# A change to a kernel

A Trainium2 kernel in raw Bass. Each change is traced through the code before it is run; then its result is given, and at the end why.

## The inputs

From the reference program:

~~~python
D_MODEL = 1024
BATCH = 1
SEQ = 512
DEPTH = 1
CHUNK = 64
Q_BLOCK = 128
HEAD_DIM = 64
N_DIFF_HEADS = 4
N_SB_HEADS = 8
DIFF_WIDTH = N_DIFF_HEADS * 2 * HEAD_DIM
SB_WIDTH = N_SB_HEADS * HEAD_DIM
MIX_WIDTH = DIFF_WIDTH + SB_WIDTH
IN_WIDTH = 3 * MIX_WIDTH
D_FF = 4 * D_MODEL
ROPE_THETA = 10000.0
NORM_EPS = 1e-6
N_MOD = 6
DEPTH_2 = 2
N_MIXERS = 2
EXPAND = 2
D_INNER = EXPAND * D_MODEL
CONV_WIDTH = 31
CONV_IN_PROJ = 3 * D_INNER
RET_HEADS = 4
RET_QK_DIM = D_MODEL // RET_HEADS
RET_V_DIM = D_INNER // RET_HEADS
RET_IN_PROJ = 2 * RET_HEADS * RET_QK_DIM + 2 * D_INNER
CHUNK_2 = 128
ROPE_BASE = 10000.0
EPS = 1e-6
N_CONV_LAYERS = (DEPTH_2 + 1) // 2
N_RET_LAYERS = DEPTH_2 // 2
_first_inputs = second_inputs
_narrow_inputs = second_inputs
M_HEADS = 8
M_DQK = 64
M_DV = 128
M_QK = M_HEADS * M_DQK
M_V = M_HEADS * M_DV
M_CONV = 4
S_HEADDIM = 64
S_INNER = D_MODEL
S_HEADS = S_INNER // S_HEADDIM
S_GROUPS = 4
S_STATE = 128
S_CONV = 4
D_FF_3 = 2752
FFN_CONV = 3
def setup_inputs(seed=0):
    out = dict(first_inputs(seed))
    for name, value in second_inputs(seed + 1).items():
        if name != "x":
            out[name + "_2"] = value
    for name, value in third_inputs(seed + 2).items():
        if name != "x":
            out[name + "_3"] = value
    return out
def setup_inputs(seed=0):
    import zlib
    import numpy as np
    out = dict(_drawn_inputs(seed))
    spreads = {}
    factors = {'mix_norm_g': 3.235, 'lambda_q1': 5.858, 'lambda_k2': 8.0, 'diff_subln_g': 4.43}
    for name, (base, spread) in spreads.items():
        noise = np.random.default_rng([zlib.crc32(name.encode()), seed]).standard_normal(out[name].shape)
        drawn = base * np.exp(spread * noise) if base else spread * noise
        out[name] = __import__('jax').numpy.asarray(drawn.astype(out[name].dtype))
    for name, factor in factors.items():
        out[name] = (out[name] * factor).astype(out[name].dtype)
    return out
~~~

## The kernel

This version passes the check below. Parts that the changes do not touch are left out, as marked.

~~~python
import math
from contextlib import ExitStack, contextmanager
import concourse.bass as bass
import numpy as np
from concourse import mybir
F32 = mybir.dt.float32
F32R = mybir.dt.float32r
I32 = mybir.dt.int32
ALU = mybir.AluOpType
ACT = mybir.ActivationFunctionType
AX_X = mybir.AxisListType.X
ds = bass.ds
P = 128
S = 512
# ... lines 15 to 23 left out
CONV_K = 31
# ... lines 25 to 31 left out
CONST_SQ = ["ident", "ones", "rot", "diff_mask", "strict", "strict_neg", "neg_upper", "neg_ones", "causal_neg"]
EXP_AND_LOG = "natural_log_exp_and_others"
def constants():
# ... lines 35 to 44 left out
    sq = {
        "ident": np.eye(P, dtype=f),
# ... lines 47 to 82 left out
def col(st, name, c, rows=P):
# ... lines 84 to 139 left out
def apart(nc, name, *parts):
    steps = []
    for n, part in enumerate(parts):
        before = meeting(nc, f"{name}{n}")
# ... lines 144 to 165 left out
def load_parts(nc, st, t):
# ... lines 167 to 174 left out
    moves, r, st.col0 = [], 0, {}
# ... lines 176 to 178 left out
        st.col0[name] = r
# ... lines 180 to 221 left out
    def _(act):
# ... lines 223 to 230 left out
        for c in range(KC):
            act.wait_ge(xt_turned, c + 1)
            act.activation(st.X[:, c, :], st.PS[:, c % 4, :], ACT.Copy).then_inc(x_out, 1)
    def small_loads(sp):
        sp.dma_start(st.squares[:, 2:, :].rearrange("p s n -> p (s n)"), t["squares"][:, 2 * P:]).then_inc(others_in, 16)
        for n, name in enumerate(("lambda_q1", "lambda_k1", "lambda_q2", "lambda_k2")):
            sp.dma_start(lam[:, n, :], t[name].to_broadcast([P, 64])).then_inc(lam_in, 16)
    @beside_weights.scalar
    def _(act):
# ... lines 240 to 242 left out
        for n, (name, h) in enumerate((("m_i_bias_3", M_HEADS), ("m_f_bias_3", M_HEADS),
# ... lines 244 to 254 left out
    def _(pe):
        pe.wait_ge(squares_in, 16)
        pe.wait_ge(x_in, 16)
        for c in range(KC):
            if c >= 4:
                pe.wait_ge(x_out, c - 3)
            for b in range(NB):
                mm = pe.transpose(st.PS[:, c % 4, b * P:(b + 1) * P], xt[:, b, c * P:(c + 1) * P], st.ident)
            mm.then_inc(xt_turned, 1)
        pe.wait_ge(first_rows_in, 16 * len(first_moves))
        pe.transpose(st.PS[:, 7, 0:P], rows[:, 0, :], st.ident).then_inc(turned, 1)
# ... lines 266 to 271 left out
    def _(pe):
        pe.wait_ge(rows_in, 16 * len(other_moves))
        for s in range(1, 8):
            mm = pe.transpose(st.PS[:, 4 + (s - 1) // 4, (s - 1) % 4 * P:(s - 1) % 4 * P + used[s]],
                              rows[0:used[s], s, :], st.ident[0:used[s], 0:used[s]])
        mm.then_inc(turned, 1)
    @columns.scalar
    def _(act):
        act.wait_ge(turned, 2)
        act.activation(st.params[:, P:5 * P], st.PS[:, 4, :], ACT.Copy)
        act.activation(st.params[:, 5 * P:n_rows], st.PS[:, 5, 0:tail_rows], ACT.Copy).then_inc(params_out, 1)
# ... lines 283 to 290 left out
    def _(dve):
        dve.wait_ge(others_in, 16)
        for k, name in enumerate(("ident", "causal_neg", "strict_neg")):
# ... lines 294 to 307 left out
def modulation_parts(nc, st, t, c_act, first_turned, norm_sum):
# ... lines 309 to 311 left out
    N, BY_PE = 4, (2, 5)
# ... lines 313 to 320 left out
    sums = st.A[:, 24:24 + len(by_dve), :].rearrange("p c (h n) -> p (c h) n", h=2)
# ... lines 322 to 326 left out
    def load(sp, slot, s, turn, c0):
        sp.wait_ge(free[s], turn + 1)
        sp.sem_inc(asked, 1)
        sp.dma_start(slot, w[:, :, ds(c0, TW)]).then_inc(landed[s], 16)
# ... lines 331 to 346 left out
    def _(pe):
        column = lambda n, b: st.PS[:, 6, 2 * n + b:2 * n + b + 1]
        def add_up(k):
            pe.wait_ge(added, k + 1)
            for b in range(2):
                for odd in range(2):
                    mm = pe.matmul(column(by_dve[k], b), sums[:, 2 * k + odd, b * P:(b + 1) * P],
                                   st.ones[:, 0:1], start=(odd == 0), stop=(odd == 1))
# ... lines 355 to 374 left out
    def accumulate(dve, tile, even, odd):
        for k in range(KC):
            a = odd if k % 2 else even
# ... lines 378 to 384 left out
    def _(dve):
        dve.wait_ge(c_act, 1)
        for k, n in enumerate(by_dve):
            dve.wait_ge(landed[n % N], 16 * (n // N) + 16)
            accumulate(dve, SLOT(n % N), sums[:, 2 * k, :], sums[:, 2 * k + 1, :])
# ... lines 390 to 406 left out
    def _(dve):
        dve.drain()
        with dve.Fori(0, later // N) as i:
            for s in range(N):
                dve.wait_ge(landed[s], i * 16 + 16 * (rounds + 1))
                even = later_sums[:, ds(i * N + s, 1), :]
                accumulate(dve, LATER_SLOT(s)[:, :, :], even.rearrange("p a n -> p (a n)"), odd_sum)
                dve.drain().then_inc(free[s], 1)
                dve.tensor_tensor(even.rearrange("p a n -> p (a n)"), even.rearrange("p a n -> p (a n)"), odd_sum, ALU.add)
# ... lines 416 to 437 left out
def norm_part(nc, st, name, src, width, eps, gain, shift=None, out=None, split=None, centre=False,
# ... lines 439 to 468 left out
    def _(act):
# ... lines 470 to 482 left out
        def hi(c):
# ... lines 484 to 487 left out
            else:
                act.activation(split[0][c], y[c], ACT.Copy).then_inc(hi_in, 1)
# ... lines 490 to 526 left out
def first_norm_parts(nc, st, src, eps, gain, shift, hi, lo, scratch, eps_in):
    ctx = ExitStack()
    squared, added, rstd_in, scaled, hi_in, lo_in = sems(nc, ctx, "n1", "squared added rstd scaled hi lo")
    sums, apply = Part(ctx), Part(ExitStack())
# ... lines 531 to 535 left out
    @sums.scalar
# ... lines 537 to 566 left out
    return sums, apply, norm_sum, lambda k: (lo_in, k + 1)
class EarlyNorm:
    def __init__(self, nc, st, name, src_seg, eps, gain, split, shift=None, inner=None, scratch=19):
        self.nc, self.st, self.src, self.eps, self.gain, self.split = nc, st, src_seg, eps, gain, split
# ... lines 571 to 587 left out
        self.sums = [st.PS[:, 6 + k, :] for k in range(n)]
        self.rstd = st.PS[:, 6, :]
        self.scales = [1.0] if not inner else [None, 1.0]
        src_seg.after = self.after_tile
# ... lines 592 to 602 left out
    def scalar(self, act):
        st, X = self.st, self.st.X
        def squares(c):
# ... lines 606 to 610 left out
            for k, out in enumerate(self.halves_of_squares(c)):
# ... lines 612 to 614 left out
        def raw(c):
            act.activation(self.RH[c], X[:, c, :], ACT.Copy, scale=self.gain[c]).then_inc(self.raw_hi, 1)
# ... lines 617 to 629 left out
        else:
            act.activation(self.acc[0], self.sums[0], ACT.Ln, bias=st.eps_col(self.eps))
# ... lines 632 to 636 left out
        for c in range(8):
# ... lines 638 to 641 left out
            else:
                act.activation(self.split[0][c], y, ACT.Copy).then_inc(self.hi_in, 1)
        for c in range(8 * bool(self.inner)):
            act.activation(X[:, c, :], X[:, c, :], ACT.Copy, scale=self.inner[3][c]).then_inc(self.gained, 1)
# ... lines 646 to 649 left out
    def after_tile(self, dve, i, p):
        for c in (4 * i + 2 * p, 4 * i + 2 * p + 1):
            if c >= 6:
                continue
# ... lines 654 to 660 left out
    def vector(self, dve):
        st, X = self.st, self.st.X
# ... lines 663 to 665 left out
        if self.inner:
            e = self.inner[1]
            dve.wait_ge(self.total, self.last_total)
            dve.tensor_scalar(self.sq[1][0], self.sums[1], e, None, ALU.add)
            dve.tensor_scalar(self.acc[1], self.sums[1], e, None, ALU.add).then_inc(self.mixed, 1)
            dve.drain()
            dve.scalar_tensor_tensor(self.acc[0], self.sq[1][0], self.eps, self.sums[0],
# ... lines 673 to 686 left out
    def tensor_shift(self, pe, wh, wl):
# ... lines 688 to 690 left out
        for b in range(2):
            for k in range(KC):
                for n, w in enumerate((wh, wl)):
# ... lines 694 to 696 left out
    def tensor_sums(self, pe):
        pe.wait_ge(self.added, 5)
        pe.wait_ge(self.squared, 8)
        for out, a, q in zip(self.sums, self.acc, self.sq):
            for n, x in enumerate((a, q[0], q[1])):
# ... lines 702 to 704 left out
        st = self.st
# ... lines 706 to 721 left out
class CentredNorm:
    EARLY, HALF = 6, 2
    def __init__(self, nc, st, name, src_seg, eps, gain, bias, split=None, pre=None, scratch=None):
        self.st, self.src, self.gain, self.bias, self.split, self.pre = st, src_seg, gain, bias, split, pre
# ... lines 726 to 736 left out
        spare = lambda k: scratch[:, k, :]
# ... lines 738 to 745 left out
        src_seg.after = self.after_tile
# ... lines 747 to 759 left out
    def after_tile(self, dve, i, p):
        X = self.st.X
        for c in (4 * i + 2 * p, 4 * i + 2 * p + 1):
            if not 1 <= c < self.EARLY:
                continue
# ... lines 765 to 785 left out
        pe.matmul(self.SUMSQ, self.st.ones, self.sq[c], start=(c == 0 and not self.pre),
                  stop=(c == KC - 1)).then_inc(self.summed, 1)
# ... lines 788 to 806 left out
    def scalar(self, act):
        st, X = self.st, self.st.X
# ... lines 809 to 811 left out
        def own(c):
# ... lines 813 to 817 left out
            act.activation(X[:, c, :], X[:, c, :], ACT.Copy, scale=self.pre[0][c]).then_inc(self.gained, 1)
# ... lines 819 to 824 left out
        act.activation(self.pivot, self.TOTAL, ACT.Copy, scale=1.0 / (self.EARLY * P)).then_inc(self.pivot_in, 1)
# ... lines 826 to 833 left out
        act.activation(self.offset, self.rest, ACT.Copy).then_inc(self.offset_kept, 1)
# ... lines 835 to 893 left out
def split_part(nc, st, name, src, hi, lo):
# ... lines 895 to 899 left out
    def _(act):
        act.wait_ge(made, 1)
        for c in range(len(src)):
            act.activation(hi[c], src[c], ACT.Copy).then_inc(hi_in, 1)
# ... lines 904 to 917 left out
class Seg:
    def __init__(self, w, rhs, rounds, phases, stride=2 * TW, mode="features", row0=0, rows=D, width=TW, ready=None, pieces=None):
# ... lines 920 to 930 left out
        for p, ph in enumerate(phases):
# ... lines 932 to 939 left out
    def posted_at(self, i, p):
        at = [q for q, ph in enumerate(self.phases) if ph.dve]
        return i * len(at) + (self.post0 + at.index(p) + 1)
    def staged_at(self, i, p):
        at = [q for q, ph in enumerate(self.phases) if ph.stages]
        return i * len(at) + (self.stage0 + at.index(p) + 1)
    def made_at(self, i, p):
        at = [q for q, ph in enumerate(self.phases) if ph.halves]
# ... lines 948 to 956 left out
    def all_ready(self, _):
        return self.posted, self.posted_at(self.rounds - 1, max(q for q, ph in enumerate(self.phases) if ph.dve))
# ... lines 959 to 987 left out
def keep_busy(pe, st, bank, n):
    for _ in range(n):
        pe.matmul(bank[:, 0:P], st.ones, st.ident, start=True, stop=True)
# ... lines 991 to 994 left out
def weights_part(st, ctx, weight_sems, steps):
# ... lines 996 to 999 left out
    for g in steps:
        if isinstance(g, Part):
            continue
# ... lines 1003 to 1020 left out
        before = sum((g.base + q) % 2 == slot for q in range(p))
# ... lines 1022 to 1032 left out
    def among_products(pe, g, j, ks):
# ... lines 1034 to 1043 left out
        for k in ks:
            for b, m in blocks:
                for n, (w, x) in enumerate(((wh, hi), (wh, lo), (wl, hi))):
# ... lines 1047 to 1071 left out
    def _(sp):
        def seg(g):
            full, rem = divmod(g.rows, P)
            body = g.w[g.row0:g.row0 + full * P, :].rearrange("(k p) n -> p k n", p=P)
            for t, turn, slot, i, p in seg_tiles(sp, g):
# ... lines 1077 to 1080 left out
                if g.wide:
                    sp.dma_start(wide_slot(dst), body[:, p * HALF_K:(p + 1) * HALF_K, ds(c0, 2 * TW)]).then_inc(landed[slot], 16)
                    if g.beside_load:
                        g.beside_load(sp, i, p)
                    continue
                if g.pieces:
                    for at, c0, n in g.pieces[p]:
                        sp.dma_start(dst[:, 0:full, at:at + n], body[:, :, ds(c0, n)]).then_inc(landed[slot], 16)
                    continue
                sp.dma_start(dst[:, 0:full, 0:g.width], body[:, :, ds(c0, g.width)]).then_inc(landed[slot], 16)
                if rem:
                    sp.dma_start(dst[0:rem, full, 0:g.width],
                                 g.w[g.row0 + full * P:g.row0 + g.rows, ds(c0, g.width)]).then_inc(landed[slot], 16)
# ... lines 1094 to 1097 left out
    def _(dve):
        def seg(g):
# ... lines 1100 to 1104 left out
            for t, turn, slot, i, p in seg_tiles(dve, g):
# ... lines 1106 to 1111 left out
                if not ph.dve:
                    continue
# ... lines 1114 to 1117 left out
                if ph.halves:
                    ins.then_inc(made, 1)
                    hi, lo = (h[:, ds(i * 4 + (2 * p + g.chunk0), 2), :] for h in ph.halves)
# ... lines 1121 to 1161 left out
    def _(pe):
        def wide(g):
            order, (hi, lo) = wide_order(g), g.rhs
            for t, turn, slot, i, p in seg_tiles(pe, g):
                pe.wait_ge(split_done, t + SLOTS + 1)
                wh, wl = wide_slot(st.Wh[:, slot]), wide_slot(st.Wl[:, slot])
                for at, b in enumerate(order):
# ... lines 1169 to 1172 left out
                    for k in range(HALF_K):
                        for n, (w, x) in enumerate(((wh, hi), (wh, lo), (wl, hi))):
# ... lines 1175 to 1180 left out
        def seg(g):
# ... lines 1182 to 1187 left out
            for t, turn, slot, i, p in seg_tiles(pe, g):
# ... lines 1189 to 1204 left out
                for k, rows, b, m in order:
# ... lines 1206 to 1217 left out
                    for n, (w, x) in enumerate(((wh, hi), (wh, lo), (wl, hi))):
# ... lines 1219 to 1231 left out
    def _(act):
        for s in range(SLOTS):
            act.nop().then_inc(freed[s], 1)
        def round_stage(g, ph, i, p):
            act.wait_ge(made, g.made_at(i, p))
            act.activation(ph.halves[0][:, ds(i * 4 + (2 * p + g.chunk0), 2), :], st.stage[:, g.stage_of(p), :, :],
                           ACT.Copy).then_inc(rounded, 1)
        def wide(g):
            order = wide_order(g)
            for t, turn, slot, i, p in seg_tiles(act, g):
                if p == 0:
                    continue
                for at, b in enumerate(order):
# ... lines 1245 to 1251 left out
        def seg(g):
# ... lines 1253 to 1256 left out
            for t, turn, slot, i, p in seg_tiles(act, g):
                ph = g.phases[p]
                if not ph.act:
# ... lines 1260 to 1263 left out
                    continue
# ... lines 1265 to 1286 left out
def to_chunks(st, c0, func=ACT.Copy, scale=1.0, step=4):
    def act(e, acc, i, p):
        return e.activation(st.A[:, ds(i * step + (c0 + 2 * p), 2), :], acc, func, scale=scale)
    return act
def to_tokens(view):
    def take_bank(e, bank, i, b):
        return e.activation(view[:, b, ds(i * (2 * TW), 2 * TW)], bank, ACT.Copy)
# ... lines 1294 to 1302 left out
def add_to_x(st, gate=None, x_scale=1.0):
    def dve(e, acc, i, p):
        for b in range(2):
            x = st.X[:, ds(i * 4 + (2 * p + b), 1), :]
            a = acc[:, b:b + 1, :]
            if gate is not None:
                ins = e.scalar_tensor_tensor(x, a, gate[:, ds(i * 4 + (2 * p + b), 1)], x, ALU.mult, ALU.add)
# ... lines 1310 to 1315 left out
def rope_parts(nc, st, t, tables_free, groups=((0, 4, 1), (5, 2, 6), (3, 7))):
# ... lines 1317 to 1350 left out
def attention_part(nc, st, rope_done, hi, lo):
# ... lines 1352 to 1357 left out
    DH, SH, scale = DIFF_W // P, 8, 64 ** -0.5
# ... lines 1359 to 1381 left out
    def _(pe):
# ... lines 1383 to 1392 left out
        def turn(n):
# ... lines 1394 to 1399 left out
            for kb in range(qb + 1):
                mm = pe.transpose(TURNED[:, kb * P:(kb + 1) * P], E(n, 0)[:, kb * P:(kb + 1) * P], st.ident)
# ... lines 1402 to 1490 left out
    def _(act):
# ... lines 1492 to 1517 left out
        def copy_pair(c):
            act.wait_ge(pv_done, 2 * c + 2)
            act.activation(st.A[:, 12 + c, :], S_OUT, ACT.Copy).then_inc(pair_out, 1)
# ... lines 1521 to 1529 left out
        def copy_wt(n):
            act.wait_ge(turned, n + 1)
            w = (n % NB + 1) * P
            act.activation(WT(n)[:, 0:w], TURNED[:, 0:w], ACT.Copy).then_inc(wt_copied, 1)
        def head_square(h):
            act.wait_ge(summed, h + 1)
            act.activation(SQ, D_OUT, ACT.Square)
            act.activation(st.A[:, h, :], D_OUT, ACT.Copy)
# ... lines 1538 to 1545 left out
        def high(c):
            if c < DH:
                act.wait_ge(head_out, c + 1)
            act.activation(hi[c], RESULT[c], ACT.Copy).then_inc(hi_in, 1)
# ... lines 1550 to 1578 left out
    def _(dve):
# ... lines 1580 to 1608 left out
        def weights(n):
# ... lines 1610 to 1626 left out
        weights(0)
        for h in range(SH):
            maxima(2 * h + 1)
            later_max(h)
            weights(2 * h + 1)
# ... lines 1632 to 1634 left out
            if 2 * h + 2 < last:
                weights(2 * h + 2)
# ... lines 1637 to 1669 left out
        act.activation(half_sin, ang, ACT.Sin, scale=0.5).then_inc(sine, 1)
# ... lines 1671 to 1704 left out
def retention_part(nc, st, t):
# ... lines 1706 to 1751 left out
    def _(act):
# ... lines 1753 to 1758 left out
        for h in range(RET_HEADS):
            if h >= 2:
                act.wait_ge(normed, 4 * (h - 1))
            for e in range(4):
# ... lines 1763 to 1766 left out
                act.activation(O(h, e), st.PS[:, 2 + e, :], ACT.Copy).then_inc(copied, 1)
# ... lines 1768 to 1811 left out
def to_heads(st):
    def take_bank(e, bank, i, b):
        return e.activation(heads_with_one(st)[:, b, ds(i * 4, 4), 0:P],
                            bank.rearrange("p (a n) -> p a n", a=4), ACT.Copy)
    return take_bank
def gates_parts(nc, st, rows_ready):
# ... lines 1818 to 1858 left out
        act.activation(t1, t1, ACT.Exp, scale=-1.0)
# ... lines 1860 to 1862 left out
        act.activation(floor, t2, ACT.Exp, scale=-1.0).then_inc(floor_in, 1)
    @rest.tensor
    def _(pe):
        pe.wait_ge(scanned, 1)
        pe.wait_ge(floor_in, 1)
        for n, rows in enumerate((g_i, floor)):
            for b in range(NB):
                at = (n * NB + b) * M_HEADS
                mm = pe.transpose(st.PS[:, 6, at:at + M_HEADS], rows[:, b * P:(b + 1) * P], st.ident[hs, hs])
        mm.then_inc(turned, 1)
    return part, rest
def mlstm_part(nc, st, beside, next_beside):
# ... lines 1875 to 1892 left out
    def _(pe):
# ... lines 1894 to 1916 left out
        def turn(h):
# ... lines 1918 to 1922 left out
            for q in range(NB):
                mm = pe.transpose(SPREAD(h)[:, q * P:(q + 1) * P], O(h)[:, q * P:(q + 1) * P], st.ident)
# ... lines 1925 to 1952 left out
    def _(act):
# ... lines 1954 to 1966 left out
        def out(h):
            act.wait_ge(turned, h + 1)
            act.activation(O(h), SPREAD(h), ACT.Copy,
# ... lines 1970 to 1995 left out
    def _(dve):
# ... lines 1997 to 2022 left out
        dve.tensor_tensor(causal, st.sq["strict"], st.ident, ALU.add)
# ... lines 2024 to 2049 left out
def steps_parts(nc, st, rows_ready):
# ... lines 2051 to 2059 left out
    def _(dve):
        dve.drain().then_inc(free, 1)
        dve.memset(st.Bl[:, 0, :].bitcast(F32), 0.0)
        dve.tensor_tensor(st.Bl[:, 1, 0:S_HEADS], st.ident[:, 0:S_HEADS], st.ident[:, 32:32 + S_HEADS], ALU.add)
# ... lines 2064 to 2099 left out
        act.activation(t1, t1, ACT.Exp, scale=-1.0)
# ... lines 2101 to 2108 left out
    def _(pe):
# ... lines 2110 to 2112 left out
        for n, rows in enumerate((total, dt, grown, left)):
            for b in range(NB):
                mm = pe.transpose(st.PS[:, 6, 64 * n + 16 * b:64 * n + 16 * b + 16], rows[:, b * P:(b + 1) * P],
                                  st.ident[hs, hs])
        mm.then_inc(turned, 1)
    return part, rest
def mamba_inputs_part(nc, st, name, first, x_ready, banks_free):
# ... lines 2120 to 2126 left out
    def _(pe):
        pe.wait_ge(*banks_free)
        for c in range(first, first + 4):
            pe.wait_ge(*x_ready(c))
            for b in range(NB):
                mm = pe.transpose(st.PS[:, 4 + c % 4, b * P:(b + 1) * P], st.A[:, 16 + c, b * P:(b + 1) * P], st.ident)
# ... lines 2133 to 2142 left out
def mamba_parts(nc, st, b_ready, c_ready, x_done, beside):
# ... lines 2144 to 2160 left out
    sums = lambda h: st.PS[:, (6, 7, 4, 5)[h] if h < 4 else 2 + h % 2, :]
# ... lines 2162 to 2184 left out
    def _(pe):
# ... lines 2186 to 2188 left out
        for b in range(NC):
            for g in range(S_GROUPS):
                mm = pe.transpose(st.PS[:, 4 + b, g * P:(g + 1) * P], st.A[:, 24 + g, b * P:(b + 1) * P], st.ident)
            mm.then_inc(bt_in, 1)
        pe.matmul(st.PS[:, 7, 0:64], st.ident[:, P - 1:P].to_broadcast([P, P]), st.spare[:, 9, 64:128],
                  start=True, stop=True).then_inc(end_in, 1)
    @turn.scalar
    def _(act):
        for b in range(NC):
            act.wait_ge(bt_in, b + 1)
            act.activation(BT[b], st.PS[:, 4 + b, :], ACT.Copy).then_inc(bt_kept, 1)
        act.wait_ge(end_in, 1)
        act.activation(st.spare[:, 9, 192:256], st.PS[:, 7, 0:64], ACT.Copy).then_inc(dec_in, 1)
# ... lines 2202 to 2214 left out
    def _(act):
        act.wait_ge(s_in, 1)
        act.activation(STATE[0], S_NEW, ACT.Copy).then_inc(state_in, 1)
        for g in range(2):
            act.wait_ge(cb_in, g + 1)
            act.activation(st.A[:, 24 + g, :], scores(g), ACT.Copy).then_inc(kept, 1)
    @part.tensor
    def _(pe):
        def spread_sums(h):
# ... lines 2224 to 2231 left out
            pe.matmul(sums(h), pick(h), rows, start=True, stop=False)
            pe.matmul(sums(h), st.ident_r, st.causal_neg_r.unsqueeze(1).to_broadcast([P, NB, P]),
# ... lines 2234 to 2256 left out
        def back(c):
# ... lines 2258 to 2260 left out
            for q in range(NB):
                mm = pe.transpose(st.PS[:, 6 + c % 2, q * P:(q + 1) * P], XT[:, q, c * P:(c + 1) * P], st.ident)
# ... lines 2263 to 2295 left out
    def _(act):
        for h in range(S_HEADS):
# ... lines 2298 to 2303 left out
            for q in range(NB):
                ins = act.activation(W(h)[:, q * P:(q + 1) * P], sums(h)[:, q * P:(q + 1) * P], ACT.Exp,
# ... lines 2306 to 2362 left out
def group_norm_parts(nc, st, src, gain, hi, lo, src_ready):
# ... lines 2364 to 2380 left out
    def _(act):
# ... lines 2382 to 2387 left out
        for c in range(8):
            act.wait_ge(scaled, c + 1)
            act.activation(hi[c], src[c], ACT.Copy).then_inc(hi_in, 1)
# ... lines 2391 to 2399 left out
                dve.wait_ge(hi_in, min(c - 1, 8))
                dve.tensor_tensor(lo[c - 3], src[c - 3], hi[c - 3].bitcast(F32), ALU.subtract).then_inc(done, 1)
    return squares, part
def store_part(nc, st, out, chunk_done):
    ctx = ExitStack()
    turned, half_copied, vector_copied, scalar_copied, stored = sems(
        nc, ctx, "out", "turned half_copied vector_copied scalar_copied stored")
    Y = st.A[:, 0:8, :].rearrange("p (b c) n -> p b (c n)", b=NB)
    half = lambda h: slice(4 * P * h, 4 * P * h + 4 * P)
    part = Part(ctx)
    @part.tensor
    def _(pe):
        keep_busy(pe, st, st.PS[:, 1, :], 18)
        for c in range(KC):
            pe.wait_ge(*chunk_done(c))
            for b in range(NB):
                mm = pe.transpose(st.PS[:, 2 * b + c // 4, (c % 4) * P:(c % 4 + 1) * P],
                                  st.X[:, c, b * P:(b + 1) * P], st.ident)
            mm.then_inc(turned, 1)
    @part.vector
    def _(dve):
        dve.wait_ge(turned, 4)
        for b in range(NB):
            dve.tensor_copy(Y[:, b, half(0)], st.PS[:, 2 * b, :]).then_inc(half_copied, 1)
        dve.wait_ge(turned, 8)
        for b in range(2, NB):
            dve.tensor_copy(Y[:, b, half(1)], st.PS[:, 2 * b + 1, :]).then_inc(vector_copied, 1)
    @part.scalar
    def _(act):
        act.wait_ge(turned, 8)
        for b in range(2):
            act.activation(Y[:, b, half(1)], st.PS[:, 2 * b + 1, :], ACT.Copy).then_inc(scalar_copied, 1)
    @part.sync
    def _(sp):
        to = out[0].rearrange("(b p) n -> p b n", p=P)
        sp.wait_ge(half_copied, NB)
        sp.dma_start(to[:, :, half(0)], Y[:, :, half(0)]).then_inc(stored, 16)
        sp.wait_ge(scalar_copied, 2)
        sp.dma_start(to[:, 0:2, half(1)], Y[:, 0:2, half(1)]).then_inc(stored, 16)
        sp.wait_ge(vector_copied, 2)
        sp.dma_start(to[:, 2:4, half(1)], Y[:, 2:4, half(1)]).then_inc(stored, 16)
        sp.wait_ge(stored, 48)
    return part
def short_conv(st, e, out, acc, taps, weight, rows):
    for back in range(taps):
        for b, m in enumerate(rows):
            w = weight(taps - 1 - back, b, m)
            if back == 0:
                ins = e.tensor_scalar(out[0:m, b, :], acc[0:m, b, :], w, None, ALU.mult)
            else:
                ins = e.scalar_tensor_tensor(out[0:m, b, back:S], acc[0:m, b, 0:S - back], w,
                                             out[0:m, b, back:S], ALU.mult, ALU.add)
        if back < taps - 1:
            e.drain()
    return ins
def param(st, name, c, m=P):
    return st.params[0:m, ds(c + st.col0[name], 1)]
def conv_tiles(st, w, rhs, n, col0, dst, name, bias, taps, first=0):
    def dve(e, acc, i, p):
        return short_conv(st, e, st.A[:, ds(i * 4 + (dst + 2 * p), 2), :], acc, taps,
                          lambda k, b, m: param(st, f"{name}{k}", i * 4 + (2 * p + b + first)), (P, P))
    def act(e, acc, i, p):
        for b in range(2):
            x = st.A[:, ds(i * 4 + (dst + 2 * p + b), 1), :]
            ins = e.activation(x, x, ACT.Silu, bias=param(st, bias, i * 4 + (2 * p + b + first)))
        return ins
    return tiles(w, rhs, n, col0, act=act, dve=dve, order="dve+act")
def conv_module_steps(nc, st, w, rhs, rescale):
    ctx = ExitStack()
    products, half_in, begun, gate_free, pool_done, going, summed, diagonals_in, tapped = sems(
        nc, ctx, "dw", "products half_in begun gate_free pool_done going summed diagonals tapped")
    pad = CONV_K - 1
    U = st.spare[:, 0:3, :].rearrange("p c n -> p (c n)")[:, 0:2 * (S + 32)].rearrange("p (b n) -> p b n", b=2)
    gate = st.spare[:, 3:5, :]
    sums = st.PS[:, 4:8, :]
    halfway = st.spare[:, 5:7, :]
    wts = st.spare[:, 9, 0:2 * CONV_K].rearrange("p (k b) -> p k b", b=2)
    pool_sum = st.spare[:, 10:12, :]
    PROD = (pool_sum, gate, st.spare[:, 12:14, :], st.spare[:, 14:16, :], st.extra[:, :, :], st.A[:, 14:16, :])
    BESIDE = len(PROD)
# ... lines 2480 to 2487 stand in the diff
    def clear(e):
        for b in range(2):
            e.memset(U[:, b, 0:pad], 0.0)
    def sigmoid(e, acc, i, p):
        e.wait_ge(gate_free, i * 2 + (p // 3 + 1))
        e.sem_inc(going, 1)
        return e.activation(gate, acc, ACT.Sigmoid)
    def silu(e, acc, i, p):
# ... lines 2496 to 2506 stand in the diff
                e.activation(sums[:, 2 * (k % 2) + b, :], U[:, b, k:k + S], ACT.Identity,
                             bias=param(st, "conv_dw_b_2", i * 4 + (2 * (p // 3) + b)) if n == 0 else 0.0,
                             scale=wts[:, k, b:b + 1]).then_inc(begun, 1)
        for k in range(BESIDE):
            for b in range(2):
                ins = e.activation(PROD[k][:, b, :], U[:, b, k:k + S], ACT.Copy, scale=wts[:, k, b:b + 1])
            ins.then_inc(products, 1)
    def glu(e, acc, i, p):
        e.tensor_copy(wts, weights[:, :, ds(i * 4 + 2 * (p // 3), 2)])
        e.tensor_tensor(U[:, 0, pad:pad + S], acc[:, 0, :], gate[:, 0, :], ALU.mult)
        e.drain().then_inc(half_in, 1)
        e.tensor_tensor(U[:, 1, pad:pad + S], acc[:, 1, :], gate[:, 1, :], ALU.mult)
        return e.drain()
    def add_products(e, i, p):
        first = isinstance(i, int) and i == 0 and p < 3
        if first and p == 2:
            rescale(e)
        if first or p % 3 == 2 or isinstance(i, int) and i == LAST:
            return
        add_half(e, i * 2 + (p // 3 - 1), p % 3)
    def add_products_last(e, i, p):
        if i == 0 and p in ADDED:
            add_half(e, 2 * LAST + (p // 3 - 1), ADDED[p])
    def add_half(e, pair, half):
        e.wait_ge(products, pair * BESIDE + (half + 1) * (BESIDE // 2))
        if half == 0:
            e.sem_inc(going, 1)
        for k in range(1, BESIDE // 2) if half == 0 else range(BESIDE // 2, BESIDE):
            ins = e.tensor_tensor(pool_sum, pool_sum, PROD[k], ALU.add)
            if k == 1:
                ins.then_inc(gate_free, 1)
            e.drain()
        if half == 1:
# ... lines 2540 to 2568 stand in the diff
        e.tensor_tensor(halfway, sums[:, 0:2, :], pool_sum, ALU.add)
        e.drain()
        e.tensor_tensor(st.A[:, ds(i * 4 + 2 * h, 2), :], halfway, sums[:, 2:4, :], ALU.add).then_inc(summed, 2)
    def phases(first, products_of, conv_of):
        after = lambda act: lambda e, acc, i, p: act(e, acc, i + first, p)
        of = []
        for h in range(2):
            c0 = (2 * first + h) * TW
            of += [Phase(D_INNER + c0, act=after(sigmoid), order="gate"),
                   Phase(c0, dve=after(glu), takes=3 * h, more=conv_of, act_more=products_of),
                   Phase(2 * D_INNER + c0, act=after(silu))]
        return of
    def products_last(e, i, p):
        act_products(e, LAST, p, (last.posted, last.posted_at(i, p)), p < 3)
        if p < 3:
            for b in range(2):
                for n, k in enumerate(DIAGONAL):
                    e.activation(diagonal(b, n), st.ident, ACT.Copy,
                                 scale=weights[:, k, 14 + b:15 + b]).then_inc(diagonals_in, 1)
    def conv_last(e, i, p):
        h = p // 3
        if h == 0:
            return conv(e, LAST, p)
        even, odd = ([k for k in range(BESIDE + 2, CONV_K) if k % 2 == n and k not in DIAGONAL] for n in range(2))
        ahead = even[:len(even) - len(odd)]
        rest = [k for pair in zip(odd, even[len(ahead):]) for k in pair]
# ... lines 2595 to 2603 stand in the diff
                e.drain()
# ... lines 2605 to 2611 stand in the diff
                               start=(n == 0), stop=(n == len(DIAGONAL) - 1))
            mm.then_inc(tapped, 1)
    seg = Seg(w, rhs, LAST, phases(0, lambda e, i, p: act_products(e, i, p, (seg.posted, seg.posted_at(i, p))), conv),
              stride=2 * TW)
    seg.beside = add_products
    last = Seg(w, rhs, 1, phases(LAST, products_last, conv_last))
    last.beside = add_products_last
    last.first_sums = lambda e: add_half(e, 7, 0)
    last.last_sums = lambda e: add_half(e, 7, 1)
    clearing = Part(ctx)
    clearing.vector(clear)
    clearing.gpsimd(lambda e: e.nop().then_inc(gate_free, 1))
    seg.within = lambda pe, i, p, k: (tensor_begin(pe, (seg.posted, seg.posted_at(i, p - 1)), i, p // 3)
                                      if (p % 3, k) == (2, 4) else None)
    last.within = lambda pe, i, p, k: (tensor_taps(pe) if (p, k) == (5, 6) else
                                       tensor_begin(pe, (last.posted, last.posted_at(0, 1)), LAST, 0)
                                       if (p, k) == (2, 4) else None)
    last.chunk_ready = lambda c: (summed, c + 1)
    last.all_posted = lambda: (last.posted, last.posted_at(0, 4))
    return clearing, seg, last
def conv_norm_parts(nc, st, name, src, eps, gain, shift, times, split, conv_in):
    ctx = ExitStack()
    (pivot_in, early_summed, rest_read, rest_summed, centred_p, centred_v, squared, added, var_in, rstd_in, scaled,
     silued, timed, hi_in, lo_in, offset_in, offset_off) = sems(
        nc, ctx, name, "pivot_in early_summed rest_read rest_summed centred_p centred_v squared added var_in "
                       "rstd scaled silued timed hi lo offset_in offset_off")
    n, width = len(src), D_INNER
    EARLY, BY_POOL, HALF, RING = 10, 10, 8, 5
    LATE = (14, 15)
    by_vector = [*LATE, *range(BY_POOL, LATE[0])]
    order = [*range(BY_POOL), *by_vector]
    TOTAL, SUMSQ, REST = st.PS[:, 0, :], st.PS[:, 1, :], st.PS[:, 2, :]
    pivot, logs = st.spare[:, 7, :], st.spare[:, 12, :]
    pivot_v, offset, rstd, square_mean = (st.PS[:, k, :] for k in range(3, 7))
    rest, rest_sq = st.spare[:, 14, :], st.spare[:, 13, :]
    ring = [st.spare[:, 3, :], st.spare[:, 4, :], st.spare[:, 8, :], st.extra[:, 0, :], st.extra[:, 1, :]]
    groups = [(0, 0, (8, 9, 10)), (0, 1, (11, 12, 13)), (1, 0, (14, 15))]
    part = Part(ctx)
    part.ready = lambda k: (lo_in, k + 1)
    @part.tensor
    def _(pe):
        pe.wait_ge(*conv_in.all_posted())
        for c in range(EARLY):
            pe.wait_ge(*conv_in.chunk_ready(c))
            mm = pe.matmul(TOTAL, st.ones, src[c], start=(c == 0), stop=(c == EARLY - 1))
        mm.then_inc(early_summed, 1)
        pe.wait_ge(pivot_in, 1)
        for c in range(EARLY, 14):
            pe.wait_ge(*conv_in.chunk_ready(c))
            mm = pe.matmul(REST, st.ones, src[c], start=(c == EARLY), stop=False)
        mm.then_inc(rest_read, 1)
        def square(k):
            pe.wait_ge(squared, k + 1)
            pe.matmul(SUMSQ, st.ones, ring[k % RING], start=(k == 0), stop=(k == n - 1)).then_inc(added, 1)
        for k in range(BY_POOL):
            square(k)
        for m, c in enumerate(LATE):
            pe.wait_ge(centred_v, m + 1)
            mm = pe.matmul(REST, st.ones, src[c], start=False, stop=(c == LATE[-1]))
        mm.then_inc(rest_summed, 1)
        for k in range(BY_POOL, n):
            square(k)
    def centre_by_pivot(pool):
        pool.wait_ge(pivot_in, 1)
        for c in range(BY_POOL):
            pool.tensor_tensor(src[c], src[c], pivot, ALU.subtract).then_inc(centred_p, 1)
    @part.scalar
    def _(act):
        act.drain()
        act.wait_ge(early_summed, 1)
        act.activation(pivot, TOTAL, ACT.Copy, scale=1.0 / (EARLY * P)).then_inc(pivot_in, 1)
        act.activation(pivot_v, TOTAL, ACT.Copy, scale=1.0 / (EARLY * P)).then_inc(pivot_in, 1)
        for k, c in enumerate(order):
            if k < BY_POOL:
                act.wait_ge(centred_p, k + 1)
            else:
                act.wait_ge(centred_v, k - BY_POOL + 1)
            if k >= RING:
                act.wait_ge(added, k - RING + 1)
            act.activation(ring[k % RING], src[c], ACT.Square).then_inc(squared, 1)
# ... lines 2692 to 2695 left out
        act.activation(rstd, logs, ACT.Exp, scale=-0.5).then_inc(rstd_in, 1)
# ... lines 2697 to 2699 left out
        def hi(c):
            act.wait_ge(timed, c + 1)
            act.activation(split[0][c], src[c], ACT.Copy).then_inc(hi_in, 1)
# ... lines 2703 to 2723 left out
    def _(dve):
        dve.drain()
        dve.wait_ge(pivot_in, 2)
        for n_late, c in enumerate(by_vector):
# ... lines 2728 to 2780 left out
def gated_ffn_steps(nc, st, t, H, B, first_ready):
# ... lines 2782 to 2787 left out
    def pair(g, j0, rounds, width, ready, join=False):
# ... lines 2789 to 2792 left out
        def out(a, i):
            return a[:, ds(i * 2 + j0, 2), :]
# ... lines 2795 to 2799 left out
        def gate_silu(e, acc, i, p):
            for b, m in enumerate(rows):
                x = gate[0:m, ds(i * 2 + (j0 + b), 1), :]
                ins = e.activation(x, x, ACT.Silu, bias=param(st, "fgb", chunk(i, b), m))
            return ins
        def product(e, acc, i, p):
            tap = lambda back, b, m: param(st, f"fv{FFN3_K - 1 - back}", chunk(i, b), m)
            src = lambda b, m, n: joined[0:m, 0:n] if join and b == 1 else acc[0:m, b, 0:n]
            for b, m in enumerate(rows):
                e.tensor_scalar(early[0:m, b, 1:S], src(b, m, S - 1), tap(1, b, m), None, ALU.mult)
            e.drain()
            for b, m in enumerate(rows):
# ... lines 2812 to 2814 left out
            for b, m in enumerate(rows):
# ... lines 2816 to 2818 left out
            at = lambda a, b, m: a[0:m, ds(i * 2 + (j0 + b), 1), :]
            for b, m in enumerate(rows):
# ... lines 2821 to 2823 left out
            for b, m in enumerate(rows):
# ... lines 2825 to 2827 left out
        def high(e, i, p):
            for b, m in enumerate(rows):
                e.wait_ge(product_in, i * len(rows) + (first_block + b + 1))
                c = ds(i * 2 + (j0 + b), 1)
                e.activation(B[0][0:m, c, :], val[0:m, b:b + 1, :], ACT.Copy).then_inc(high_in, 1)
# ... lines 2833 to 2858 left out
def program(nc, t, out):
    ctx = ExitStack()
    st = Store()
# ... lines 2862 to 2865 left out
    with ctx:
        base = -(-nc.sbuf_base // 32) * 32
        st.Bh, st.Bl = sb("Bh", [P, KC, S], F32R), sb("Bl", [P, KC, S], F32R)
        st.spare = nc.alloc_sbuf_tensor_at("spare", [P, 2 * KC, S], F32, offset=base)
        assert nc.sbuf_base >= base + 2 * KC * S * 4
        st.X = sb("X", [P, KC, S])
        early = -(-nc.sbuf_base // 32) * 32
        st.A = sb("A", [P, 32, S])
        st.early = nc.alloc_sbuf_tensor_at("early", [P, 2 * KC, S], F32R, offset=early)
        assert nc.sbuf_base == early + 32 * S * 4
        st.raw = sb("raw", [P, 8, S])
        st.Wh, st.Wl = sb("Wh", [P, SLOTS, KC, TW], F32R), sb("Wl", [P, SLOTS, KC, TW], F32R)
        st.Hh, st.Hl = sb("Hh", [P, KC, S], F32R), sb("Hl", [P, KC, S], F32R)
        st.params = sb("params", [P, 8 * P])
        st.squares = sb("squares", [P, len(CONST_SQ), P])
        st.round_sq = sb("round_sq", [P, 3, P], F32R)
        st.ident_r, st.causal_neg_r, st.strict_neg_r = (st.round_sq[:, k, :] for k in range(3))
        st.small = sb("small", [P, 16])
        st.cols = sb("cols", [P, 128])
        mod = sb("mod", [P, 64])
        st.heads = sb("heads", [16, 8])
        st.skip, st.skip_row = sb("skip", [P, 8]), sb("skip_row", [P, S_HEADS])
        st.inv_freq = sb("inv_freq", [P, 1])
        misc = sb("misc", [P, 8])
        st.extra = sb("extra", [P, 2, S])
        st.vec = sb("vec", [P, KC, 2], F32R)
        st.vec_sum = sb("vec_sum", [P, 8])
        st.gain_3_4 = sb("gain_3_4", [P, 2 * KC])
        st.PS = ctx.enter_context(nc.psum_tensor("PS", [P, 8, S], F32))
        st.mod, st.gain = mod[:, 0:48], mod[:, 48:64]
        st.neg_lam, st.subln = misc[:, 0:1], misc[:, 1:2]
        st.eps = {1e-6: misc[:, 2:3], 1e-5: misc[:, 3:4], 1e-5 * 1e-6: misc[:, 4:5]}
        st.eps_col = lambda e: st.eps[e]
        st.sq = {n: st.squares[:, k, :] for k, n in enumerate(CONST_SQ)}
        st.ident, st.ones = st.sq["ident"], st.sq["ones"]
        st.raw_slot = lambda s: st.raw[:, 4 * s:4 * s + 4, :].rearrange("p c (h n) -> p (c h) n", h=2)
        st.stage = st.A[:, 28:32, :].rearrange("p (s b) n -> p s b n", s=2)
# ... lines 2903 to 2948 left out
        def second_steps(attention, done):
# ... lines 2950 to 2977 left out
            conv_out = [tiles(t["conv_w_out_2"][0], rhs, 4, 0, row0=n * D, dve=add_to_x(st),
                              ready=lambda k, n=n: norm5.ready(8 * n + k)) for n, rhs in enumerate((H, B))]
# ... lines 2980 to 3002 left out
        def gates_and_steps(e, acc, i, p):
            e.activation(st.extra[0:S_HEADS, 1, :], acc[2 * GATE_ROWS:2 * GATE_ROWS + S_HEADS, 0, :], ACT.Copy)
            e.activation(st.A[0:M_HEADS, 24, :], acc[0:M_HEADS, 0, :], ACT.Copy)
            return e.activation(st.A[0:M_HEADS, 25, :], acc[GATE_ROWS:GATE_ROWS + M_HEADS, 0, :], ACT.Copy)
# ... lines 3007 to 3009 left out
        def third_steps():
# ... lines 3011 to 3013 left out
            def gated_o(first):
                return lambda i, p: o[:, 2 * p:2 * p + 2, ds(i + first, 1), :].rearrange("p b i n -> p (b i) n")
            def to_parts(e, acc, i, p):
# ... lines 3017 to 3019 left out
                hi = st.Bh[:, ds(i * 4 + 2 * p, 2), :]
                e.tensor_copy(hi, g)
                e.drain()
                return e.tensor_tensor(st.Bl[:, ds(i * 4 + 2 * p, 2), :], g, hi.bitcast(F32), ALU.subtract)
            def to_a(e, acc, i, p):
                return e.tensor_tensor(st.A[:, ds(i * 4 + (8 + 2 * p), 2), :], st.A[:, 2 * p:2 * p + 2, :],
# ... lines 3026 to 3045 left out
        def hold_z(e, acc, i, p):
            for b in range(2):
                ins = e.activation(held_z[b], acc[:, b, :], ACT.Copy)
# ... lines 3049 to 3051 left out
        def fourth_steps():
            def times_h(e, s, acc, i, p):
                return e.tensor_tensor(s, s, st.A[:, ds(i * 4 + (17 + 2 * p), 2), :], ALU.mult)
            def gated(e, acc, i, p):
                return e.tensor_tensor(st.A[:, ds(i * 4 + (8 + 2 * p), 2), :], acc,
                                       st.A[:, ds(i * 4 + 2 * p, 2), :], ALU.mult)
# ... lines 3058 to 3072 left out
            def wait_for_sigmoid(e, acc, i, p):
                return e.activation(waiting[2 * i + p], acc, ACT.Copy)
            def other_gate():
                part = Part(ExitStack())
                @part.scalar
                def _(act):
                    for j, x in enumerate(waiting):
# ... lines 3080 to 3103 left out
        def fifth_steps():
# ... lines 3105 to 3126 left out
            def merge(e, s, acc, i, p):
                e.tensor_tensor(s, acc, st.A[:, ds(i * 4 + 2 * p, 2), :], ALU.mult)
                e.drain()
                return e.tensor_tensor(s, s, st.A[:, ds(i * 4 + (8 + 2 * p), 2), :], ALU.add)
# ... lines 3131 to 3165 left out
~~~

## The check

Each version is built for the chip and then run in the instruction-level simulator with its race detector on. The run must end, and the outputs must be finite and agree with the reference within bounds. A version can fail by a data race, a semaphore race, a deadlock, NaN or inf, wrong values, a read of memory that it has not written, or a refusal by the build. The simulator fills memory that was never written with NaN and refuses most reads of bytes that still belong to an earlier tile.

## Change 1, to the kernel above

~~~diff
--- before.py
+++ after.py
@@ -2480,8 +2480,8 @@
     LAST = 3
     DIAGONAL = range(BESIDE + 1, BESIDE + 9, 2)
     diagonal = lambda b, n: st.spare[:, 7 + b, n * P:(n + 1) * P]
-    BEGIN, AHEAD = (BESIDE + 1, BESIDE + 3), 3
-    begin_diagonal = lambda n: st.spare[:, 9, (1 + n) * P:(2 + n) * P]
+    BEGIN, AHEAD = (BESIDE + 1, BESIDE + 3), 5
+    begin_diagonal = lambda b, n: (st.spare[:, 9, (1 + n) * P:(2 + n) * P], st.spare[:, 8, n * P:(n + 1) * P])[b]
     ADDED = {0: 0, 1: 1, 3: 0, 5: 1}
     dw0 = st.col0["dw0"]
     weights = st.params[:, dw0:dw0 + 16 * CONV_K].rearrange("p (k c) -> p k c", c=16)
@@ -2496,11 +2496,12 @@
         return e.activation(st.A[:, ds(i * 4 + (16 + 2 * (p // 3)), 2), :], acc, ACT.Silu)
     def act_products(e, i, p, posted, looped=True):
         if looped:
-            for n, k in enumerate(BEGIN):
-                e.activation(begin_diagonal(n), st.ident, ACT.Copy,
-                             scale=weights[:, k, ds(i * 4 + (2 * (p // 3) + 1), 1)]).then_inc(diagonals_in, 1)
+            for b in range(2):
+                for n, k in enumerate(BEGIN):
+                    e.activation(begin_diagonal(b, n), st.ident, ACT.Copy,
+                                 scale=weights[:, k, ds(i * 4 + (2 * (p // 3) + b), 1)]).then_inc(diagonals_in, 1)
         e.wait_ge(half_in, i * 2 + (p // 3 + 1))
-        for n, b in ((0, 0), (0, 1), (1, 0)) if looped else ((0, 0), (0, 1)):
+        for n, b in ((0, 0), (0, 1)):
                 if n == 0 and b == 1:
                     e.wait_ge(*posted)
                 k = BESIDE + n
@@ -2540,29 +2541,27 @@
             e.drain().then_inc(pool_done, 1)
     def conv(e, i, p):
         h = p // 3
-        even, odd = ([k for k in range(BESIDE + 2, CONV_K) if k % 2 == n] for n in range(2))
+        even, odd = ([k for k in range(BESIDE + 2, CONV_K) if k % 2 == n and k not in BEGIN]
+                     for n in range(2))
         pairs = [k for pair in zip(odd, even[AHEAD:]) for k in pair]
         for at, k in enumerate(even[:AHEAD] + pairs + odd[len(even) - AHEAD:]):
             for b in range(2):
-                if k == BEGIN[1] and b == 1:
-                    continue
                 if at == 0:
-                    e.wait_ge(begun, i * 6 + (3 * h + b + 1))
+                    e.wait_ge(begun, i * 4 + (2 * h + b + 1))
                 if k == odd[0]:
-                    e.wait_ge(begun, i * 6 + (3 * h + 3))
-                if k == odd[1] and b == 1:
-                    e.wait_ge(tapped, i * 2 + (h + 1))
+                    e.wait_ge(tapped, i * 4 + (2 * h + b + 1))
                 s = sums[:, 2 * (k % 2) + b, :]
                 e.scalar_tensor_tensor(s, U[:, b, k:k + S], wts[:, k, b:b + 1], s, ALU.mult, ALU.add)
             if k % 2 == 0 or at >= AHEAD + len(pairs):
                 e.drain()
         finish(e, i, h)
     def tensor_begin(pe, posted, i, h):
-        pe.wait_ge(diagonals_in, i * 4 + (2 * h + 2))
+        pe.wait_ge(diagonals_in, i * 8 + (4 * h + 4))
         pe.wait_ge(*posted)
-        for n, k in enumerate(BEGIN):
-            mm = pe.matmul(sums[:, 3, :], begin_diagonal(n), U[:, 1, k:k + S], start=(n == 0), stop=(n == 1))
-        mm.then_inc(tapped, 1)
+        for b in range(2):
+            for n, k in enumerate(BEGIN):
+                mm = pe.matmul(sums[:, 2 + b, :], begin_diagonal(b, n), U[:, b, k:k + S], start=(n == 0), stop=(n == 1))
+            mm.then_inc(tapped, 1)
     def finish(e, i, h):
         e.drain()
         e.wait_ge(pool_done, i * 2 + (h + 1))
@@ -2595,9 +2594,9 @@
         for at, k in enumerate(ahead + rest):
             for b in range(2):
                 if at == 0:
-                    e.wait_ge(begun, LAST * 6 + (3 + b + 1))
+                    e.wait_ge(begun, LAST * 4 + (2 + b + 1))
                 if at == len(ahead):
-                    e.wait_ge(tapped, LAST * 2 + 1 + b + 1)
+                    e.wait_ge(tapped, LAST * 4 + 2 + b + 1)
                 s = sums[:, 2 * (k % 2) + b, :]
                 e.scalar_tensor_tensor(s, U[:, b, k:k + S], wts[:, k, b:b + 1], s, ALU.mult, ALU.add)
             if at < len(ahead) or k % 2 == 0:
@@ -2605,7 +2604,7 @@
         finish(e, LAST, h)
     def tensor_taps(pe):
         pe.wait_ge(last.posted, last.posted_at(0, 4))
-        pe.wait_ge(diagonals_in, LAST * 4 + 2 + 2 * len(DIAGONAL))
+        pe.wait_ge(diagonals_in, LAST * 8 + 4 + 2 * len(DIAGONAL))
         for b in range(2):
             for n, k in enumerate(DIAGONAL):
                 mm = pe.matmul(sums[:, 2 + b, :], diagonal(b, n), U[:, b, k:k + S],
~~~

### Trace

1. Hunks in order.
 - H1: `AHEAD` goes from 3 to 5. `begin_diagonal(b, n)` keeps `spare[:, 9, P:3P]` for b=0 and adds `spare[:, 8, 0:2P]` for b=1.
 - H2: `act_products` builds four diagonals per half instead of two, and drops the ScalarE start of tap 7, b=0.
 - H3: `conv` leaves both BEGIN taps out of `odd` and waits on new counts of `begun` and `tapped`. `tensor_begin` writes `sums[2]` and `sums[3]` (banks 6 and 7) with two `tapped` increments.
 - H4: `conv_last` has new wait values.
 - H5: `tensor_taps` has a new `diagonals_in` value.

2. Tap coverage. `BESIDE` is 6 and `BEGIN` is (7, 9). Taps 0..5 go to `PROD`. Tap 6 goes through ScalarE into `sums[0]`/`sums[1]`. Taps 7 and 9 go through TensorE for both b. For DVE, `even` = 8..30 (12 taps) and `odd` = 11..29 (10 taps). With `AHEAD` 5 there are five even taps, then `zip(odd, even[5:])` gives 7 pairs, then `odd[12-5:]` = `odd[7:]` gives 3. The total is 5+14+3 = 22 = 12+10, so each tap is taken once. The bias enters once, at n == 0.

3. `begun` count. Each half now gives two increments. Half (i,h) waits `i*4 + 2h + b + 1`: the first is 1,2; i=1,h=1 is 7,8; LAST,h=0 is 13,14. `conv_last` with h=1 waits `12+2+b+1` = 15,16, and the non-looped call issues the same two activations. These agree.

4. `tapped` count. `mm.then_inc(tapped, 1)` sits inside `for b`, so each half gives two. The first waits are 1,2; i=2,h=1 is 11,12; LAST,h=0 is 13,14. `tensor_taps` then adds one per b, giving 15,16, against `LAST * 4 + 2 + b + 1` = 15,16. These match.

5. `diagonals_in` count. There are four per looped half: waits are 4, 8, ..., 24 for `seg` and 28 for `last`. `DIAGONAL` = 7,9,11,13 adds 2*4 = 8, giving 36. The wait is `24 + 4 + 8` = 36. Every wait names the whole count issued so far by one in-order engine, so no later increment can fill in for an earlier one.

6. Bank 6: does TensorE overwrite it while DVE still reads the previous half? `tensor_begin` waits `*posted` for phase p-1, which is the `glu` of this half. DVE runs the previous half's `finish` before that `glu`, and `glu` ends in `return e.drain()`. The old reads of `sums[2:4]` are finished by then. ScalarE writes only banks 4 and 5 here, so it does not share a bank with TensorE. DVE touches banks 6 and 7 first at `k == odd[0]`, which is tap 11, after the per-b `tapped` wait. This place holds.

7. DVE read after write in `conv`: positions 0..4 are even, and each is followed by `e.drain()`. In the pairs, an odd and an even tap use different banks and the drain follows the even one. The three tail odds have `at >= 19` and drain each time. Nothing is exposed.

8. `U`: TensorE now also reads `U[:, 0, ...]`. The next `glu` overwrites it on DVE after `conv` has waited `tapped` for both b, so those reads are done. `posted` covers the write before it.

9. Reuse of the begin diagonals between ordinary halves. ScalarE rewrites `spare[:, 9, ...]` and now `spare[:, 8, 0:2P]` in `act_products`, called for phase 1 (or 4). Does something order that after TensorE's reads? The reads are placed at `(p % 3, k) == (2, 4)`. ScalarE's `silu` of that phase 2 consumes an accumulator finished by later matmuls, and TensorE matmuls complete in program order. The next half's `act_products` comes behind that `silu`. For `seg`, and on entry to `last`, the reuse is ordered.

10. Reuse inside `last`. `diagonal = lambda b, n: st.spare[:, 7 + b, n * P:(n + 1) * P]` puts b=1, n=0 and n=1 at `spare[:, 8, 0:256]`. `begin_diagonal(1, 0)` and `begin_diagonal(1, 1)` are the same bytes. In the old code the begin diagonals lay only in `spare[:, 9]`, disjoint from both rows.
 ScalarE in `products_last` at p=1 does the following in order:
 - it writes begin diagonals with `weights[:, 7, 13]` and `weights[:, 9, 13]` into row 8;
 - it waits `half_in` >= 7 and `*posted` for phase 1;
 - it issues two tap-6 activations and twelve products;
 - because `p < 3`, it goes on to `e.activation(diagonal(b, n), ...)` with column `14 + b`, and for b=1 that overwrites row 8 at 0:256 with column 15's weights.

11. Is that overwrite ordered after the matmuls reading `begin_diagonal(1, n)`? The reads come from `last.within` at `(p, k) == (2, 4)`, inside phase 2's products. They announce completion by `tapped`, on which only DVE waits in the printed lines. ScalarE's waits before the overwrite are `half_in` and `posted`. Both are satisfied by phase 1's `glu`, and neither follows the phase 2 matmuls. DVE's `conv`, which does wait on `tapped`, comes after the `glu` post. The `silu` that would supply an order belongs to phase 2 and comes after the phase 1 `act_more` call. The dispatch lines 1260-1263 are left out, but the `posted_at(i, p)` argument and the `act_more=products_of` placement on phase 1 fix the call's place.

12. The two accesses are therefore a TensorE read and a ScalarE write of `spare[:, 8, 0:256]` with nothing between them. The Trainium skill (the architecture overview) describes the engines as independent processors that only semaphores order. If the write comes first, tap 7 and 9 of the b=1 chunk of that half use another channel's weights. Values depend on timing, while the missing edge is present on every schedule.

13. Remaining places. Row 9 for b=0 is at columns 128:384 and `wts` is at 0:62, so they are disjoint. Diagonals for b=0 go to row 7, which no begin diagonal uses. Row 8 as a ring slot in `conv_norm_parts` is written after `pivot_in`, behind `early_summed` and the preceding products. Operands are fp32 SBUF for the matmul and fp32 PSUM output of 512 columns, which fits one bank.

14. Weighing. The counts, banks and tap list are consistent, so no hang or certain arithmetic fault appears. The one fault is the overlap of `begin_diagonal(1, n)` with `diagonal(1, n)` in the last segment's first half. The forecast is that the race detector reports an unordered ScalarE write against the TensorE read there.

Verdict before the run: it fails with a data race (chance of passing: 8 in 100).

### Result

The version failed with a data race.

~~~text
RaceCondition: Single-core race (core 0)
WRITE(spare_49) without proper synchronization with prior op READ(spare_49) which is PE instruction #3803, but this WRITE is only synchronized with PE instructions through #3776.
Prior Instruction I-4997 :  PE Matmult out=[dt.float32@PS_set+3584:[[4096, 128], [1, 512]]] in=[dt.float32@spare_49_set+551:[[8192, 128], [1, 512]], dt.float32@spare_49_set+4096:[[8192, 128], [1, 128]]] start_tensor_calc=True stop_tensor_calc=False tile_size=(128, 128) tile_position=(0, 0) 
Current Instruction I-11430 : ACT Activation out=[dt.float32@spare_49_set+4096:[[8192, 128], [1, 128]]] in=[dt.float32@squares_set:[[1152, 128], [1, 128]], 0, dt.float32@params_set+360:[[1024, 128], [1, 1]], 0] func=ActivationFunctionType.Copy  update:S[dw_diagonals]++1
~~~

## Trying a fix

Steps 10 and 11 found this fault: `spare_49`+4096 is row 8, column 0, shared by `begin_diagonal(1, 0)` and `diagonal(1, 0)`; PE #3803 reads it beside `U` at +551, while ACT I-11430 writes it, synchronized only through #3776. A wait on `tapped` supplies the edge without new space.

~~~diff
--- before.py
+++ after.py
@@ -2582,4 +2582,6 @@
         if p < 3:
             for b in range(2):
+                if b == 1:
+                    e.wait_ge(tapped, LAST * 4 + 2)
                 for n, k in enumerate(DIAGONAL):
                     e.activation(diagonal(b, n), st.ident, ACT.Copy,
~~~

Fourteen `tapped` increments mean that both begin products of the last segment's first half have completed, so row 8 is free. The two later increments are by TensorE, after the counted ones. The new risk is a cycle: ScalarE now waits for phase 2 in phase 1. Its diagonals, `begun` and `products` come earlier, and DVE already waits for `tapped` in that phase, so a deadlock seems unlikely; the left-out dispatch keeps some doubt. Chance of passing: 85 in 100.

The patched version passed the check.

The passing run confirms that the wait closes the reported race with no deadlock or other fault under the simulator (the patched version was not run on a chip). It cures the fault and keeps all of change 1. It gives up building the b=1 diagonals ahead of phase 2's begin matmuls: of ScalarE's diagonals, only the begin ones and those for b=0 come before the wait. Only n=0 and n=1 share bytes, so n=2 and n=3 could be built before the wait. The forecast's doubt about the left-out dispatch ended in no failure.

## Why change 1 failed

A write that reuses another engine's operand bytes needs a wait that follows that engine's read. The rule comes from the message, and the Trainium skill's architecture overview agrees: engines are ordered only by semaphores. Before the change, the begin diagonals lay in row 9, which no `diagonal` uses. A chip can be harmed, depending on timing (not run): an early write gives taps 7 and 9 of chunk 13 the weights of chunk 15.

The trace in hindsight. The forecast was right, and steps 10 and 11 decided it. Recounted and holding: 22 DVE taps, `begun` 15 and 16, `tapped` 15 and 16, `diagonals_in` 36, tail from position 19. Step 5's "Every wait names the whole count issued so far" is too strong: when `tensor_begin` waits for 28, ScalarE may already have issued later increments. That is harmless, because they follow the counted ones in ScalarE's order. Step 10's order is slightly off: the wait on `*posted` stands between the two tap-6 activations, not before both; the overwrite still follows both waits. Steps 9 and 11 rested partly on the left-out dispatch of `act_more`; the message bears step 11 out. The pass of the patched version, which leaves these counts as they were, supports them and the reuse between ordinary halves under the simulator. No second fault was named.

To carry over. When a change adds scratch slices in a shared buffer, compute their offsets against every other name over that row, and for each overlap look in every round for waits that order the later writer after the reader. The last, specially handled round needs this most, because another writer may run there before the new reader finishes.
